# A change to a kernel

A Trainium2 kernel in raw Bass. Each change is traced through the code before it is run; then its result is given, and at the end why.

## The inputs

From the reference program:

~~~python
D_MODEL = 2048
BATCH = 1
SEQ = 256
DEPTH = 1
N_MEM = 256
NORM_EPS = 1e-6
SSD_WIDTH = D_MODEL // 2
SSD_HEAD_DIM = 64
SSD_HEADS = SSD_WIDTH // SSD_HEAD_DIM
SSD_GROUPS = 2
SSD_HEADS_PER_GROUP = SSD_HEADS // SSD_GROUPS
SSD_STATE = 128
SSD_CONV = 4
SSD_CHUNK = 128
SSD_CONV_DIM = SSD_WIDTH + 2 * SSD_GROUPS * SSD_STATE
SSD_IN = SSD_WIDTH + SSD_CONV_DIM + SSD_HEADS
RWKV_WIDTH = D_MODEL - SSD_WIDTH
RWKV_HEAD_DIM = 64
RWKV_HEADS = RWKV_WIDTH // RWKV_HEAD_DIM
RWKV_DECAY_RANK = 96
RWKV_AAA_RANK = 96
RWKV_GATE_RANK = 256
RWKV_IN = 3 * RWKV_WIDTH + RWKV_DECAY_RANK + RWKV_AAA_RANK + RWKV_GATE_RANK
RWKV_LN_EPS = 64e-5
MIX_WIDTH = SSD_WIDTH + RWKV_WIDTH
D_IN = SSD_IN + RWKV_IN
XATTN_HEADS = 4
XATTN_HEAD_DIM = D_MODEL // XATTN_HEADS
D_FF = 4 * D_MODEL
GRID_W = 64
CTX_LEN = 256
D_MIX = D_MODEL
HEAD_DIM = 128
NA_WIDTH = D_MIX // 2
NA_HEADS = NA_WIDTH // HEAD_DIM
NA_KH = 8
NA_KW = 16
FN_WIDTH = D_MIX // 4
FN_GROUPS = 4
HY_ORDER = 2
HY_BANDS = 16
def setup_inputs(seed=0):
    out = dict(first_inputs(seed))
    for name, value in second_inputs(seed + 1).items():
        if name != "x":
            out[name + "_2"] = value
    return out
def setup_inputs(seed=0):
    import zlib
    import numpy as np
    out = dict(_drawn_inputs(seed))
    spreads = {}
    factors = {'norm_mix_g': 2.709,
     'ssd_conv_b': 6.753,
     'ssd_norm_g': 4.999,
     'rwkv_w2': 7.308,
     'rwkv_a0': 4.184,
     'rwkv_k_k': 4.581,
     'rwkv_k_a': 3.123,
     'rwkv_ln_w': 8.0,
     'rwkv_ln_b': 8.0,
     'norm_x_g': 8.0,
     'norm_mem_g': 8.0,
     'norm_ffn_g': 3.398,
     'final_norm_g': 2.852,
     'norm1_g_2': 8.0,
     'norm2_g_2': 21.844,
     'na_rpb_2': 64.0,
     'hy_conv_b_2': 40.078,
     'hy_b1_2': 7.274,
     'hy_b2_2': 8.0,
     'hy_freq_2': 8.0,
     'hy_bias_2': 8.0,
     'mix_norm_g_2': 35.392,
     'ffn_conv_b_2': 24.304,
     'final_norm_g_2': 20.679}
    for name, (base, spread) in spreads.items():
        noise = np.random.default_rng([zlib.crc32(name.encode()), seed]).standard_normal(out[name].shape)
        drawn = base * np.exp(spread * noise) if base else spread * noise
        out[name] = jnp.asarray(drawn.astype(out[name].dtype))
    for name, factor in factors.items():
        out[name] = (out[name] * factor).astype(out[name].dtype)
    return out
~~~

## The kernel

This version passes the check below. Parts that the changes do not touch are left out, as marked.

~~~python
from contextlib import ExitStack
from itertools import accumulate, islice
import concourse.bass as bass
from concourse import mybir
F32 = mybir.dt.float32
F32R = mybir.dt.float32r
ACT = mybir.ActivationFunctionType
ALU = mybir.AluOpType
AX_X = mybir.AxisListType.X
ADD, SUB, MUL, MAX, MIN = ALU.add, ALU.subtract, ALU.mult, ALU.max, ALU.min
P = 128
T = 256
# ... lines 13 to 29 left out
COLS = [("norm_mix_g", 16), ("conv_w", 48), ("conv_b", 12), ("ssd_g", 8), ("ssd_d", 8), ("dt_bias", 1),
# ... lines 31 to 35 left out
MATS = ["ident", "ones", "bones"]
MATS1 = ["cm", "l1", "t1", "t2", "t4", "t8", "t16", "t32", "strict", "incl"]
def offsets(items):
    out, at = {}, 0
# ... lines 40 to 46 left out
    def up(self, *points):
        self.n += self.by
        for point in points:
            self.points[point] = self.n
        return self.sem, self.by
    def at(self, *point):
        return self.sem, self.points.get(point[0] if len(point) == 1 else point, self.by)
# ... lines 54 to 133 left out
def bc(ap, axis, shape):
    return ap.unsqueeze(axis).to_broadcast(shape)
def build(nc, A_, out):
    top = ExitStack()
    with top:
# ... lines 139 to 142 left out
        def landing(name):
            return count(name, 16)
        def scope(side="left"):
            st = ExitStack()
            return st, lambda name, shape, dt=F32: st.enter_context(nc.sbuf_tensor(name, shape, dt, side=side))
        base, new = scope()
        PSUM = top.enter_context(nc.psum_tensor("psum", [P, 8, 512], F32))
        landing_places, place = scope()
        WRAW = [place(f"wraw{i}", [P, CS]) for i in range(NR)]
        landing_places.close()
        WLO = [new(f"wlo{i}", [P, CS], F32R) for i in range(NR)]
        WHI = [new(f"whi{i}", [P, CS], F32R) for i in range(NH)]
        off, npk = offsets(COLS)
        PK = new("pk", [P, npk])
        MT = new("mats", [P, len(MATS) * P])
        MOD = new("mod", [P, 96, 2])
        GS = new("gs", [P, 3, 16])
        SF = new("sf", [P, 31, 2])
        CB = new("comb", [P, 2])
        ident, ones, bones = (MT[:, i * P:(i + 1) * P] for i in range(3))
        s1, new = scope()
        HX = new("h1", [P, 16, 2 * T], F32R)
        HH, HL = HX[:, :, 0:T], HX[:, :, T:2 * T]
        sm, new = scope()
        M1 = new("m1", [P, len(MATS1) * P + 2 * T])
        m1 = {n: M1[:, i * P:(i + 1) * P] for i, n in enumerate(MATS1)}
        rm128 = M1[:, len(MATS1) * P:len(MATS1) * P + T]
        RS2 = rm128
        rm64 = M1[:, len(MATS1) * P + T:len(MATS1) * P + 2 * T]
        YS = new("ys", [P, 8, T])
        RC2 = new("rc2", [P, 4])
        MO0 = new("mo_0", [P, CN])
# ... lines 175 to 181 stand in the diff
        TM1 = new("tm1", [P, 8, T])
        sx.close()
        sp, new = scope()
        HF = new("hf", [P, 2, 2048])
        SPEC0 = new("spec", [P, 2, 2, 2, 512])
        DF0 = new("dft0", [P, 2, 2, T])
        ZT = new("zt", [33, T])
        FW1 = new("hw1", [33, 64])
        FW2 = new("hw2", [64, 64])
        FW3 = new("hw3", [64, 2048])
        WN = new("win", [P, 2, 2, 512])
        HD = new("hd", [64, 3, T])
        sp.close()
        rk, new = scope("right")
# ... lines 196 to 202 stand in the diff
        CBM = new("cbm", [P, 4, P])
        E = new("e", [P, 16, P])
        XD = new("xd", [P, 2, 1024])
        BM = new("bm", [P, 2, P])
        ST = new("st", [P, 2, 512])
        YK = new("yk", [P, 2, 1024])
# ... lines 209 to 214 stand in the diff
        TM2 = new("tm2", [P, 8, T])
        sx.close()
        sx, new = scope("right")
        new("still_used", [P, 16, T])
        MX = new("mem0", [P, 16, T])
        sx.close()
        sx, new = scope()
        LD, RT = (new(n, [P, 4, T]) for n in ("rld", "rrt"))
        BT, KT, VT, AT = (new(n, [P, 2, 512]) for n in ("rbt", "rkt", "rvt", "rat"))
        CC, IC, KK = (new(n, [P, 4, T]) for n in ("rc", "ric", "rkk"))
        LA, MB, MK, XI = (new(n, [P, 2, 512]) for n in ("rla", "rmb", "rmk", "rxt"))
        SR, EP = (new(n, [P, 2, T]) for n in ("rs", "rep"))
        TW = new("rtw", [96, T])
        PCE = new("rpce", [P, 4, 4])
        OK = new("romka", [P, 8])
        X4 = new("rx4", [P, 4, 512])
        STG = new("stage", [P, 2, 512])
        RING = [t.rearrange("p (a t) -> p a t", t=T) for t in (VT[:, 0, :], VT[:, 1, :], AT[:, 0, :])]
        SQR, RN, KM = (t[:, :, :].rearrange("p a n -> p (a n)").rearrange("p (j t) -> p j t", t=T) for t in (LA, MB, MK))
        B2, K2R = SQR, KM
        G2 = CC[:, :, :].rearrange("p a t -> p (a t)").rearrange("p (k n) -> p k n", k=2)
        M1C = M1[:, 0:len(MATS1) * P].rearrange("p (i t) -> p i t", t=P)
        mask = {n: M1C[:, i, 0:64] for i, n in enumerate(["eye"] + MATS1[1:])}
        sx.close()
        sm.close()
        rk.close()
        xt, new = scope("right")
        XT = new("xt", [P, 16, T])
        r0, new = scope("right")
        GX = new("g", [P, 16, 2 * T], F32R)
        GH, GL = GX[:, :, 0:T], GX[:, :, T:2 * T]
        s4, new = scope()
        TM = new("tm4", [P, 8, T])
        ACC = new("acc4", [P, T])
        AC2 = new("acc4b", [P, T])
# ... lines 250 to 252 left out
        s5, new = scope()
# ... lines 254 to 258 left out
        r1, new = scope("right")
        CH = new("chi", [P, 16, T], F32R)
        CL = new("clo", [P, 16, T], F32R)
        s5, new = scope()
# ... lines 263 to 268 left out
        kv, new = scope()
        K2 = new("k2", [P, 8, 512])
        V2 = new("v2", [P, 4, 1024])
        s6, new = scope()
# ... lines 273 to 281 left out
        s7, new = scope()
# ... lines 283 to 288 left out
        s8, new = scope()
# ... lines 290 to 293 left out
        s6.close()
        kv.close()
        AB = K2[:, 0:4, :].rearrange("p a n -> p (a n)").rearrange("p (q g t) -> p q g t", q=2, t=T)
        ZK, Q1 = K2[:, 4:6, :], K2[:, 6:8, :]
        YF = V2[:, 0:2, :].rearrange("p a (c n) -> p a c n", c=2)
        Q3 = V2[:, 2, :].rearrange("p (c n) -> p c n", c=2)
        s4, new = scope()
        TMA = new("tma", [P, 8, T])
        ACA = new("acca", [P, T])
        SQA = new("sqa", [P, 2, T])
        RSA = new("rsa", [P, 2, T])
        FX = new("h2", [P, 11, 2 * T], F32R)
        FH, FL = FX[:, :, 0:T], FX[:, :, T:2 * T]
        GA = new("ga", [P, 11, T])
        GP = new("gp", [P, 4, T + 2])
        CV = new("cv", [P, 2, T])
        UB = new("ub", [P, 4, T])
        KXD = nc.dram_tensor("kx_scratch", (P, 16, T), F32).ap()
        VXD = nc.dram_tensor("vx_scratch", (P, 2, 2048), F32).ap()
        SPD = nc.dram_tensor("spec_scratch", (P, 4096), F32).ap()
        def col(name, j=0, rows=P):
            return PK[0:rows, off[name] + j:off[name] + j + 1]
        def cols_of(name, j, n):
            return PK[:, off[name] + j:off[name] + j + n]
        w_in = [landing(f"chunk{i}") for i in range(NR)]
        hi, lo, mm = count("hi"), count("lo"), count("mm")
        ev_a, ev_v = count("evac_act"), count("evac_dve")
        ada = Stage(count, "ada")
# ... lines 322 to 328 stand in the diff
        d_xt, d_kx, d_cx, d_ms, d_df, d_fc, d_sp, d_out = (landing(n) for n in ("xt", "kx", "cx", "ms", "df", "fc", "sp", "out"))
        d_bi = [landing("bi0"), landing("bi1")]
        fills = count("fills")
        chunks, blocks_made, plain, summed = [], [], set(), {}
        def chunk(w, k0, k, m, c0, n):
            chunks.append((A_[w][(k0 + k) * P:(k0 + k + m) * P, c0:c0 + n].rearrange("(k p) n -> p k n", p=P), m, n))
            return len(chunks) - 1, k, m
        def plan(name, w, k0, kt, spans, by, together=1):
            PL[name] = []
            for group in [spans[:together]] + [[span] for span in spans[together:]]:
                ck = min(CS // group[0][1], 4)
                ids = [[] for _ in group]
                for (c0, n), mine in zip(group, ids):
                    PL[name].append((len(blocks_made), c0, n, mine))
                    blocks_made.append(by)
                for k in range(0, kt, ck):
                    m = min(ck, kt - k)
                    for (c0, n), mine in zip(group, ids):
                        mine.append(chunk(w, k0, k, m, c0, n))
                        yield
        def in_order(blocks):
            return sorted((i, bi, ci, g, n, k0, m, ids) for bi, (g, c0, n, ids) in enumerate(blocks)
                          for ci, (i, k0, m) in enumerate(ids))
        def cols(a, b, step=CN):
            return [(c, min(step, b - c)) for c in range(a, b, step)]
        def plan_ada(name, a, b):
            PL[name] = []
            for n in range(a, b):
# ... lines 357 to 517 left out
        def gemm_tok_p(e, blocks, lhs, need):
            for bi, (g, c0, n, ids) in enumerate(blocks):
                for i, k0, m in ids:
# ... lines 521 to 526 left out
                    for r, (XH, XL, sl) in enumerate(lhs):
                        o = tok_tile(g, r, n)
                        for kk in range(m):
                            k = k0 + kk
                            last = i == ids[-1][0] and kk == m - 1
                            e.matmul(o, XH[:, k, sl], w_hi[:, kk, 0:n], start=k == 0 and r * n % 512 == 0, stop=False,
                                     skip_group_check=True)
                            e.matmul(o, XL[:, k, sl], w_hi[:, kk, 0:n], start=False, stop=False, skip_group_check=True)
                            x = e.matmul(o, XH[:, k, sl], w_lo[:, kk, 0:n], start=False, stop=last, skip_group_check=True)
# ... lines 536 to 556 left out
        def ada_first_a(e):
            for g in range(4):
                e.dma_start(X0[:, 4 * g:4 * g + 4, :], A_["x"][:, 4 * g:4 * g + 4, :]).then_inc(*d_x0[g].up("all"))
            e.dma_start(MT[:, :], A_["mats"]).then_inc(*d_mt.up("all"))
            sf = SF[:, :, :].rearrange("p k m -> p m k")
            e.wait_ge(*d_pk.at("all"))
            e.activation(sf[:, 0, 0:16], cols_of("c", 0, 16), ACT.Silu)
            e.activation(sf[:, 1, 0:16], cols_of("c_ctx", 0, 16), ACT.Silu).then_inc(*ada.a.up("sf"))
        def ada_first_v(e):
            e.wait_ge(*d_mt.at("all"))
            e.reduce_max(CB[:, :], ident.rearrange("p (c r) -> p r c", r=32)[:, 0:2, :], AX_X).then_inc(*ada.v.up("comb"))
# ... lines 568 to 609 left out
        def modulation_v(e, n):
            e.wait_ge(*ada.p.at("mod", n))
            e.tensor_tensor(MOD[:, 4 * n:4 * n + 4, :], PSUM[:, ada_bank(n), 0:8].rearrange("p (n c) -> p n c", c=2),
                            bc(cols_of("ada_b", 4 * n, 4), 2, [P, 4, 2]), ADD).then_inc(*ada.v.up(("mod", n)))
# ... lines 614 to 743 left out
        def normed_v(e, s, src, tmp, rs, H, L, gain, shift):
# ... lines 745 to 748 left out
            for g in range(4):
# ... lines 750 to 752 left out
                if shift:
                    x = e.tensor_tensor(t, src[:, 4 * g:4 * g + 4, :], bc(rs, 1, [P, 4, T]), MUL)
# ... lines 755 to 805 left out
        def x_high(e, g):
            e.wait_ge(*d_x0[g].at("all"))
# ... lines 808 to 815 left out
        def mem_landed(e):
            e.wait_ge(*d_mem.at("all"))
# ... lines 818 to 827 left out
        def load_filters(e):
            e.dma_start(ZT[:, :], A_["zt"]).then_inc(*d_h1.up())
            e.dma_start(FW1[:, :], A_["hy_w1"]).then_inc(*d_h1.up())
            e.dma_start(FW2[:, :], A_["hy_w2"]).then_inc(*d_h1.up("all"))
            e.dma_start(FW3[:, :], A_["hy_w3"]).then_inc(*d_h3.up())
            e.dma_start(WN[:, :, :, :].rearrange("p a b t -> p (a b t)"), A_["win"]).then_inc(*d_h3.up("all"))
            e.dma_start(DF0[:, :, :, :].rearrange("p a b t -> p (a b t)"), A_["dft"][:, 0:1024]).then_inc(*d_df0.up("all"))
        def spectrum_g(e):
# ... lines 836 to 840 left out
            e.dma_start(SPD, SPEC0[:, :, :, :, :].rearrange("p a b c n -> p (a b c n)")).then_inc(*d_spec.up("all"))
        def spectrum_p(e):
            d = [HD[:, i, :] for i in range(3)]
            yield
            for layer, (wt, rhs) in enumerate(((FW1, ZT[:, :]), (FW2, d[2]))):
                if layer == 0:
                    e.wait_ge(*d_h1.at("all"))
# ... lines 848 to 853 left out
            e.wait_ge(*d_h3.at("all"))
# ... lines 855 to 862 left out
            e.wait_ge(*d_df0.at("all"))
# ... lines 864 to 876 left out
        def spectrum_v(e):
            d = [HD[:, i, :] for i in range(3)]
            yield
            for layer, bias in enumerate(("hy_b1", "hy_b2")):
                e.wait_ge(*spt.p.at("layer", layer))
                e.tensor_scalar(d[0], PSUM[0:64, 6 + layer, 0:T], col(bias, rows=64), col("hy_freq", rows=64), ADD,
# ... lines 883 to 905 left out
                yield
                yield
        def spectrum_a(e):
            d = [HD[:, i, :] for i in range(3)]
            yield
            for layer in range(2):
                e.wait_ge(*spt.v.at("turned", layer))
                if layer:
                    e.wait_ge(*spt.p.at("layer", 1))
                e.activation(d[2], d[0], ACT.Sin).then_inc(*spt.a.up(("sin", layer)))
                yield
            for n in range(4):
                yield
            for o in range(2):
                yield
                for ri in range(2):
                    for f in range(2):
                        e.wait_ge(*spt.p.at("spec", o, ri, f))
                        x = e.activation(SPEC0[:, o, ri, f, :], PSUM[:, 4 + 2 * ri + f, :], ACT.Copy)
                    x.then_inc(*spt.a.up(("spec", o, ri)))
                    yield
        def ssd_evac_v(e, g, q, t, what):
            e.wait_ge(*mm.at("tile", g, q))
            if t == 0:
                e.wait_ge(*fn.v.at("rs"))
            ps = tile_of(g, q)
            if t < 8:
                x = e.tensor_tensor(ZZ[:, t, :], ps, RS1[:, :], MUL)
# ... lines 934 to 940 stand in the diff
                e.wait_ge(*ev_v.at("ssd", t))
                e.activation(ZZ[:, t, :], ZZ[:, t, :], ACT.Silu).then_inc(*ssd.a.up(("gate", t)))
        def rwkv_evac_v(e, g, q, t, what):
            e.wait_ge(*mm.at("tile", g, q))
            if t == 0:
                e.wait_ge(*fills.at("zpad"))
            e.tensor_tensor(U(t), tile_of(g, q), RS1[:, :], MUL).then_inc(*ev_v.up((what, g), ("rwkv", t)))
        CONV = [8, 9, 10, 11] + list(range(8))
        def ssd_v(e):
            e.wait_ge(*ev_v.at("ssd", 20))
            e.wait_ge(*fills.at("xpad"))
            for n, j in enumerate(CONV):
                b = AC[:, j % 2, :]
                if n > 1:
                    e.wait_ge(*ssd.a.at("xs", n - 2))
                e.tensor_scalar(b, XB[:, j, 3:T + 3], col("conv_w", 36 + j), None, MUL).then_inc(*ssd.v.up())
                for i in (2, 1, 0):
                    e.wait_ge(*ssd.v.now())
                    e.scalar_tensor_tensor(b, XB[:, j, i:i + T], col("conv_w", 12 * i + j), b, MUL, ADD).then_inc(*ssd.v.up(("conv", n)))
                yield
            d = [DT[0:16, i, :] for i in range(4)]
            e.tensor_scalar(d[0], d[0], col("dt_bias", rows=16), None, ADD).then_inc(*ssd.v.up())
            e.wait_ge(*ssd.v.now())
            e.scalar_tensor_tensor(d[1], d[0], -1.0, d[0], MUL, MAX).then_inc(*ssd.v.up("abs"))
            yield
            yield
            e.wait_ge(*ssd.a.at("ln"))
            e.scalar_tensor_tensor(d[0], d[0], 0.0, d[1], MAX, ADD).then_inc(*ssd.v.up())
            e.wait_ge(*ssd.v.now())
            e.tensor_scalar(d[3], d[0], d[2][:, 0:1], -1.0, MUL, MUL).then_inc(*ssd.v.up())
            e.wait_ge(*ssd.v.now())
            e.wait_ge(*d_m1.at("all"))
# ... lines 973 to 983 stand in the diff
                e.wait_ge(*ssd.p.at("xt", c))
                if c == 0:
                    e.wait_ge(*ssd.v.at("cst"))
                e.tensor_tensor(XD[:, c, :].rearrange("p (h d) -> p h d", d=64),
                                PSUM[:, 4 + 2 * c:6 + 2 * c, :].rearrange("p b (h d) -> p (b h) d", d=64),
                                bc(DTT[:, c, :], 2, [P, 16, 64]), MUL).then_inc(*ssd.v.up(("xd", c)))
                yield
            for c in range(2):
                csb = PSUM[:, 4:8, :].rearrange("p b (h l) -> p (b h) l", l=P)
                e.wait_ge(*ssd.p.at("csb", c))
                if c == 0:
                    e.tensor_tensor(DE[:, 0, :], csb[:, :, 127], CST[:, 0, :], SUB).then_inc(*ssd.v.up("de"))
                else:
                    e.wait_ge(*ssd.p.at("yd", 0))
                for b in range(4, 8):
                    h4 = slice(4 * b - 16, 4 * b - 12)
                    e.tensor_tensor(E[:, h4, :], csb[:, h4, :], bc(CST[:, c, h4], 2, [P, 4, P]), SUB).then_inc(*ssd.v.up(("seg", c, b)))
                    e.wait_ge(*ssd.v.now())
                    e.tensor_scalar(E[:, h4, :], E[:, h4, :], 0.0, None, MIN).then_inc(*ssd.v.up(("neg", c, b)))
                    yield
                for q in range(4):
                    e.wait_ge(*ssd.a.at("exp", c, 4 + q))
                    e.tensor_tensor(E[:, 4 * q:4 * q + 4, :], E[:, 4 * q:4 * q + 4, :], bc(CBM[:, 2 * c + q // 2, :], 1, [P, 4, P]),
                                    MUL).then_inc(*ssd.v.up(("el", c, q)))
                    if q % 2:
                        yield
                if c == 0:
                    e.wait_ge(*ssd.a.at("de"))
                    e.tensor_tensor(XE.rearrange("p (h d) -> p h d", d=64), XD[:, 0, :].rearrange("p (h d) -> p h d", d=64),
                                    bc(DE[:, 0, :], 2, [P, 16, 64]), MUL).then_inc(*ssd.v.up("xe"))
# ... lines 1014 to 1035 stand in the diff
                                MUL).then_inc(*ssd.v.up(("gated", g)))
                yield
            yield
            for g in range(2):
                yield
                e.wait_ge(*ssd.a.at("rg", g))
                e.reciprocal(RGS[:, g, :], RGS[:, g, :]).then_inc(*ssd.v.up())
                e.wait_ge(*ssd.v.now())
                for j in range(4 * g, 4 * g + 4):
# ... lines 1045 to 1050 stand in the diff
                e.activation(XB[:, j, 3:T + 3], AC[:, j % 2, :], ACT.Silu, bias=col("conv_b", j)).then_inc(*ssd.a.up(("xs", n)))
                yield
            d = [DT[0:16, i, :] for i in range(4)]
            e.activation(d[2][:, 0:1], col("a_log", rows=16), ACT.Exp)
            e.wait_ge(*ssd.v.at("abs"))
            e.activation(d[1], d[1], ACT.Exp, scale=-1.0).then_inc(*ssd.a.up())
            yield
            e.wait_ge(*ssd.a.now())
# ... lines 1059 to 1064 stand in the diff
            yield
            yield
# ... lines 1067 to 1074 stand in the diff
                    e.activation(E[:, h4, :], E[:, h4, :], ACT.Exp).then_inc(*ssd.a.up(("exp", c, b)))
                    yield
                yield
                yield
                if c == 0:
                    yield
                    for g in range(2):
                        e.wait_ge(*ssd.p.at("st", g))
                        e.activation(ST[:, g, :], PSUM[:, 4 + g, :], ACT.Copy).then_inc(*ssd.a.up(("st", g)))
                yield
                if c == 0:
                    e.wait_ge(*ssd.p.at("yd", 0))
                    e.activation(YK[:, 0, :], PSUM[:, 6:8, :].rearrange("p b n -> p (b n)"), ACT.Copy).then_inc(*ssd.a.up("yk"))
                yield
            yield
            for g in range(2):
                e.wait_ge(*ssd.v.at("gated", g))
                e.activation(ZZ[:, 4 * g:4 * g + 4, :], YS[:, 4 * g:4 * g + 4, :], ACT.Square).then_inc(*ssd.a.up(("zsq", g)))
                yield
            for g in range(2):
                e.wait_ge(*ssd.p.at("ss", g))
                e.activation(RGS[:, g, :], PSUM[:, 4 + g, 0:T], ACT.Sqrt, bias=col("eps6"), scale=1.0 / 512).then_inc(*ssd.a.up(("rg", g)))
            yield
            yield
            yield
        def psum_of_ssd_read(e):
            e.wait_ge(*ssd.a.end())
            e.wait_ge(*ssd.v.end())
        def ssd_p(e):
            for n in range(12):
                yield
            d = [DT[0:16, i, :] for i in range(4)]
            yield
            yield
# ... lines 1109 to 1122 stand in the diff
                x = e.transpose(PSUM[:, 6, g * 128:g * 128 + 128], XB[:, 8 + g, 3:131], ident)
            x.then_inc(*ssd.p.up("bm"))
# ... lines 1125 to 1149 stand in the diff
                yield
                yield
                if c == 0:
                    yield
                    e.wait_ge(*ssd.v.at("xe"))
                    for g in range(2):
                        e.matmul(PSUM[:, 4 + g, :], BM[:, g, :], XE[:, g * 512:g * 512 + 512], start=True,
# ... lines 1157 to 1181 stand in the diff
            for g in range(2):
                e.wait_ge(*ssd.a.at("zsq", g))
                for i in range(4):
                    x = e.matmul(PSUM[:, 4 + g, 0:T], ones, ZZ[:, 4 * g + i, :], start=i == 0, stop=i == 3)
                x.then_inc(*ssd.p.up(("ss", g)))
            yield
            yield
            yield
        def row(j):
            return (j + 2) % 28
        def UU(a, b):
            return RK[:, row(a):row(a) + b - a, 1:T + 1]
        def U(j):
            return RK[:, row(j), 1:T + 1]
        def two(b):
            return PSUM[:, b:b + 2, :].rearrange("p b (j t) -> p (b j) t", t=T)
        def flat(t):
            return t.rearrange("p a t -> p (a t)")
        LEVELS = (2, 4, 8, 16, 32)
        def m8(n):
            return bc(mask[n], 1, [P, 8, 64])
        def m24(n):
            return bc(bc(mask[n], 1, [P, 4, 64]), 1, [P, 2, 4, 64])
        def by8(t):
            return t.rearrange("p (h t) -> p h t", t=64)
        def by24(t):
            return t.rearrange("p (b j t) -> p b j t", b=2, t=64)
        def both_banks(tq, half):
# ... lines 1210 to 1222 left out
        def load_w2(e, hf):
            c = slice(512 * hf, 512 * hf + 512)
            e.dma_start(BT[0:96, 0, :], A_["rw2"][:, c]).then_inc(*d_w2.up())
            e.dma_start(KT[0:96, 0, :], A_["ra2"][:, c]).then_inc(*d_w2.up(("half", hf)))
        def mixing_g(e):
            e.tensor_tensor(M1C[:, 1:10, 0:64], M1C[:, 1:10, 0:64], M1C[:, 1:10, 64:128], ADD).then_inc(*rw.g.up())
            e.tensor_tensor(M1C[:, 0, 0:64], ident[:, 0:64], ident[:, 64:128], ADD).then_inc(*rw.g.up("masks"))
# ... lines 1230 to 1234 left out
        def half_g(e, hf):
            c0, p0 = 512 * hf, 4 * hf
            rr, kq = UU(p0, p0 + 4), UU(8 + p0, 12 + p0)
            pce = bc(PCE[:, :, :], 3, [P, 4, 4, 64])
# ... lines 1239 to 1266 left out
            e.dma_start(G2, A_["rg2"].rearrange("(k p) n -> p k n", p=P)[:, :, c0:c0 + 512]).then_inc(*d_g2.up(("half", hf)))
# ... lines 1268 to 1273 left out
            if hf:
                e.wait_ge(*rw.p.at("s3", 1))
                e.dma_start(XT[:, :, :], A_["x"]).then_inc(*d_xt.up("all"))
            yield f"half{hf}"
        def pair_g(e, hf, tq):
# ... lines 1279 to 1293 left out
            e.tensor_tensor(EP[:, tq, :].rearrange("p (j c) -> p j c", c=64), bc(mask["eye"], 1, [P, 4, 64]),
                            bc(PCE[:, :, 1 + tq], 2, [P, 4, 64]), MUL).then_inc(*rw.g.up(("ep", *t.key)))
# ... lines 1296 to 1425 left out
        def half_a(e, hf):
# ... lines 1427 to 1452 left out
            e.activation(LD[:, :, :], LD[:, :, :], ACT.Exp).then_inc(*rw.a.up(("eld", hf)))
            yield 0.5
            e.activation(RT[:, :, :], CC[:, :, :], ACT.Exp).then_inc(*rw.a.up(("rt", hf)))
            e.activation(CC[:, :, :], CC[:, :, :], ACT.Exp, scale=-1.0).then_inc(*rw.a.up(("ec", hf)))
# ... lines 1457 to 1521 left out
        def to_heads(e, bank, src, what):
            for half in range(2):
                if half:
                    e.wait_ge(*rw.p.at(what, "left"))
                for j in (half, 2 + half):
                    r = slice(32 * j, 32 * j + 32)
                    for q in range(2):
                        at = 32 * j + 16 * q
                        x = e.matmul(PSUM[64 * q:64 * q + 64, bank + j // 2, T * half:T * half + T], ident[r, at:at + 1].to_broadcast([32, 64]),
# ... lines 1531 to 1617 left out
        def pair_p(e, hf, tq):
# ... lines 1619 to 1622 left out
            def turned(b, src, name, swapped=False):
                for j in range(4):
                    if swapped and j % 2:
                        for c in range(2):
                            ts = slice(128 * tq + 64 * c, 128 * tq + 64 * c + 64)
                            x = e.matmul(PSUM[64 - 64 * c:128 - 64 * c, b, 128 * j:128 * j + 128], src[:, j, ts], ident, start=True,
                                         stop=True)
                    else:
                        x = e.transpose(PSUM[:, b, 128 * j:128 * j + 128], src[:, j, tsl], ident)
# ... lines 1632 to 1642 left out
            def one(b, h, c, left, left_at, right, right_at, at, rows, out):
                r, o = (c ^ rows, c ^ out) if h // 2 % 2 else (c, c)
                return e.matmul(PSUM[64 * o:64 * o + 64, b, at:at + 64], cell(left, r, left_at(h)), cell(right, r, right_at(h)),
                                start=True, stop=True)
            def by_parity(half, left, left_at, right, right_at, rows, out):
                for i in range(4):
                    for b, j in ((0, i // 2 * 2), (1, i // 2 * 2 + 1)):
                        q = i % 2
                        for c in range(2):
                            x = one(b0 + b, 2 * j + q, c, left, left_at, right, right_at, T * half + 128 * q + 64 * (j // 2), rows, out)
# ... lines 1653 to 1747 left out
        def xv_evac_a(e, g, r, bi, n, what):
# ... lines 1749 to 1753 left out
            e.dma_start(VXD[:, r, n * bi:n * bi + n], stage(u)).then_inc(*d_stg[u % 4].up(("vx", u), "all"))
        def mixed_of(g):
            return YS[:, 4 * g:4 * g + 4, :] if g < 2 else UU(4 * g - 8, 4 * g - 4)
# ... lines 1757 to 1798 left out
        def factor_p(e, name, acc, bank=4, key="acc"):
# ... lines 1800 to 1814 left out
        def xhead_p(e, hd):
            for st in range(2):
                u = 2 * hd + st
                e.wait_ge(*ev_v.at("q", 4 * hd + 3))
                if u == 0:
                    e.wait_ge(*d_kx.at("all"))
# ... lines 1821 to 1828 left out
            for st in range(2):
# ... lines 1830 to 1832 left out
                for m in range(2):
                    x = e.transpose(PSUM[:, 4 + st, 128 * m:128 * m + 128], p[:, 128 * m:128 * m + 128], ident)
# ... lines 1835 to 1868 left out
        def xhead_a(e, hd):
            if hd == 0:
                product_done(e, "out")
            for st in range(2):
# ... lines 1873 to 1877 left out
                e.activation(TM[:, u % 4, :], PSUM[:, 4 + st, 0:T], ACT.Exp, bias=s[:, 1:2], scale=XSC,
# ... lines 1879 to 1910 left out
            e.scalar_tensor_tensor(r, r, 0.0, RS[:, 0, :], MAX, MUL).then_inc(*ev_v.up(("up", i, t)))
# ... lines 1912 to 1983 left out
        def v2_evac_a(e, half, g, r, bi, n, what):
            e.wait_ge(*mm.at("tile", g, r))
            e.activation(V2[:, 2 * half + r, n * bi:n * bi + n], tok_tile(g, r, n), ACT.Copy).then_inc(*ev_a.up((what, g), ("v2", half)))
# ... lines 1987 to 1994 left out
        def na_g(e, h):
            if h == 0:
                product_done(e, "v2x")
                e.dma_start(MS[:, :, :].rearrange("p a t -> p (a t)"), A_["namask"]).then_inc(*d_ms.up("all"))
            if h > 1:
                e.wait_ge(*nat.v.at("s", 2 * (h - 2) + 1))
            e.dma_start(BI[:, h % 2, :, :], A_["bias"][h].rearrange("(a p) t -> p a t", p=P)).then_inc(*d_bi[h % 2].up(("head", h)))
            if h == 0:
                e.wait_ge(*d_ms.at("all"))
# ... lines 2004 to 2011 left out
        def na_scores_p(e, u):
            h = u // 2
            if u == 0:
                e.wait_ge(*ev_a.at("v2", 1))
                e.wait_ge(*ev_a.at("k2", 0))
                e.wait_ge(*ev_a.at("v2", 0))
# ... lines 2018 to 2022 left out
        def na_turn_p(e, u):
# ... lines 2024 to 2026 left out
            for k in range(4):
                x = e.transpose(PSUM[:, 5, 128 * k:128 * k + 128], weights_of(u)[:, 128 * k:128 * k + 128], ident)
# ... lines 2029 to 2081 left out
        def na_exp_a(e, u):
            p, s = weights_of(u), SM6[:, u % 8, :]
            e.wait_ge(*nat.v.at("m", u))
            e.activation(p, p, ACT.Exp, bias=s[:, 1:2], accum_out=s[:, 2:3]).then_inc(*nat.a.up(("e", u)))
# ... lines 2086 to 2112 left out
        def fourier_p(e):
            for g in range(4):
                if g == 0:
                    e.wait_ge(*d_fc.at("all"))
# ... lines 2117 to 2254 left out
        def hyena_p(e):
            yield from idle(4)
            for o in range(2):
# ... lines 2258 to 2261 left out
                for tq in range(2):
                    for j in range(4):
                        x = e.transpose(PSUM[:, 4 + tq, 128 * j:128 * j + 128], HY[:, j, 1 + 128 * tq:129 + 128 * tq], ident)
                    x.then_inc(*hyn.p.up(("zt", o, tq)))
                    yield
                for ri in range(2):
                    e.wait_ge(*(hyn.a.at("zk", o, 1)))
                    if o == 0 and ri == 0:
                        e.wait_ge(*d_df.at("all"))
# ... lines 2271 to 2306 left out
        def second_v(e, lo_to):
# ... lines 2308 to 2314 left out
            def four(g):
                if g > 1:
                    e.wait_ge(*(sn.v.at("lo1", 3) if g == 2 else sn.v.at("lo", g - 2)))
                e.tensor_tensor(tmp2(g), XT[:, 4 * g:4 * g + 4, :], bc(RSA[:, 0, :], 1, [P, 4, T]), MUL).then_inc(*sn.v.up(("scaled", g)))
# ... lines 2319 to 2404 left out
        def sync(e):
            e.dma_start(PK[:, :], A_["pack"]).then_inc(*d_pk.up("all"))
# ... lines 2407 to 2417 left out
        def tensor(e):
            side = Side(then(lambda e: e.wait_ge(*d_mt.at("all")), e), sums_p(e, fn, TM1, False, 0.3), idle(1), spectrum_p(e))
# ... lines 2420 to 2507 left out
        def vector(e):
# ... lines 2509 to 2512 left out
            side = Side(then(ada_first_v, e), sums_v(e, fn, RS1[:, :], None, 0.3), then(fn.ended, e), spectrum_v(e))
# ... lines 2514 to 2533 left out
            e.wait_ge(*d_xt.at("all"))
# ... lines 2535 to 2625 left out
        def scalar(e):
# ... lines 2627 to 2631 left out
            side = Side(idle(1), sums_a(e, fn, X0, TM1, RS1[:, :], None, 0.3), then(fn.ended, e), spectrum_a(e))
# ... lines 2633 to 2635 left out
            e.wait_ge(*d_spec.at("all"))
# ... lines 2637 to 2676 left out
            side = Side(idle(6), norm_a(e, ctx, CX, TM, RS[:, 1, :], "eps6", CH, lambda j: GS[:, 0, j:j + 1],
                                        lambda j: MOD[:, j, 1:2], lambda e: e.wait_ge(*d_cx.at("all"))))
# ... lines 2679 to 2730 left out
            made(product)
            for t in range(13, 16):
                squares_a(e, "out2", t, ACA[:, :], SQA, "acc")
            e.wait_ge(*sn.v.at("gain"))
            second_a(e, hi_to)
            for i in range(4):
                for _ in stream(e, hi_to, 3, PL[f"ga{i}"], lambda e, g, q, t, what: gate_evac_a(e, i, g, q, t, what),
                                lambda e, t: gate_post_a(e, i, t)):
                    pass
                for _ in stream(e, hi_to, 3, PL[f"uu{i}"], lambda e, g, q, t, what: uu_evac_a(e, i, g, q, t, what), lambda e, t: uu_post_a(e, i, t),
                                lambda e, ci: ci < 1 and gate_post_a(e, i, 10)):
                    pass
                for _ in stream(e, hi_to, 3, PL[f"dd{i}"], None,
                                (lambda e, t: squares_a(e, "dd3", t, ACA[:, :], SQA, "acc")) if i == 3 else None,
                                lambda e, ci: ci < 1 and uu_post_a(e, i, 10)):
                    pass
            for t in range(14, 16):
                squares_a(e, "dd3", t, ACA[:, :], SQA, "acc")
            factor_a(e, "dd3", RSA[:, 0, :])
        def gpsimd(e):
            ada_first_g(e)
            e.wait_ge(*d_x0[3].at("all"))
            load_filters(e)
            sums_g(e, fn, TM1)
            fn.ended(e)
            spectrum_g(e)
            spt.ended(e)
            e.wait_ge(*d_spec.at("all"))
# ... lines 2759 to 2765 stand in the diff
            load_w2(e, 0)
            sums_g(e, mem, TM2)
            mixing_g(e)
            mem.ended(e)
            side = Side(half_g(e, 0), half_g(e, 1))
            side.rest()
            rw.ended(e)
            mx.ended(e)
            e.wait_ge(*ada.p.at("mod", NA0 - 1))
            for landed_all in d_stg:
                e.wait_ge(*landed_all.at("all"))
            e.dma_start(KX[:, :, :], KXD).then_inc(*d_kx.up())
            e.dma_start(VX[:, :, :], VXD).then_inc(*d_kx.up("all"))
            for t in range(16):
                squares_g(e, "out", t, ACC[:, :], SQ2, "acc")
            for t in range(16):
                squares_g(e, "xo", t, ACC[:, :], SQ2, "acc")
            xat.ended(e)
            e.dma_start(CX[:, :, :], A_["ctx"]).then_inc(*d_cx.up("all"))
            for _ in norm_g(e, ctx, TM):
                pass
            for t in range(16):
                both_squares_g(e, t)
            e.wait_ge(*ada.v.at("mod", 23))
            e.memset(HY[:, :, 0:1], 0.0).then_inc(*fills.up())
            e.memset(HY[:, :, T + 1:T + 2], 0.0).then_inc(*fills.up("hpad"))
            for h in range(8):
                for _ in na_g(e, h):
                    pass
            nat.ended(e)
            e.dma_start(DF[:, :, :, :].rearrange("p a b t -> p (a b t)"), A_["dft"]).then_inc(*d_df.up("all"))
            e.dma_start(FC[:, :], A_["fft"]).then_inc(*d_fc.up("all"))
# ... lines 2798 to 2829 left out
def _layout(inp):
# ... lines 2831 to 2846 left out
    parts = {
        "norm_mix_g": cols(a["norm_mix_g"]), "conv_w": tiles(a["ssd_conv_w"][0, :, 0]), "conv_b": cols(a["ssd_conv_b"]),
        "ssd_g": cols(a["ssd_norm_g"]), "ssd_d": cols(np.repeat(a["ssd_d"][0], 64)), "dt_bias": padded(a["ssd_dt_bias"]),
# ... lines 2850 to 2867 left out
    m1 = [c >= r, level(r, c, 1)] + [level(c, r, s) for s in (1, 2, 4, 8, 16, 32)] + [same & (r < c), same & (r <= c)]
    t = np.arange(256)
    m1 += [np.broadcast_to(t % 128 != 0, (128, 256)), np.broadcast_to(t % 64 != 0, (128, 256))]
    d["mats1"] = np.concatenate(m1, axis=1).astype(f)
    d["comb"] = np.array([[1, 0], [0, 1], [1, 0], [0, 1]], f)
    d["sel"] = np.repeat(np.eye(16), 128, axis=1).astype(f)
# ... lines 2874 to 2885 left out
    cl, sl = np.cos(w * (np.outer(t, t) % 256)), np.sin(w * (np.outer(t, t) % 256))
# ... lines 2887 to 2889 left out
    d["fft"] = np.ascontiguousarray(np.concatenate([km(cl * n), km(-sl * n), cd, sd], axis=1).astype(f))
# ... lines 2891 to 2928 left out
~~~

## The check

Each version is built for the chip and then run in the instruction-level simulator with its race detector on. The run must end, and the outputs must be finite and agree with the reference within bounds. A version can fail by a data race, a semaphore race, a deadlock, NaN or inf, wrong values, a read of memory that it has not written, or a refusal by the build. The simulator fills memory that was never written with NaN and refuses most reads of bytes that still belong to an earlier tile.

## Change 1, to the kernel above

~~~diff
--- before.py
+++ after.py
@@ -175,7 +175,7 @@
         sb, new = scope()
         ZZ = new("zz", [P, 8, T])
         XB = new("xb", [P, 12, T + 3])
-        DT = new("dt", [16, 4, T])
+        DT = new("dt", [P, 4, T])
         RS1 = new("rs1", [P, T])
         sx, new = scope()
         X0 = new("x0", [P, 16, T])
@@ -196,7 +196,6 @@
         RK = new("rk", [P, 28, T + 1])
         sc, new = scope()
         AC = new("cacc", [P, 2, T])
-        SEL = new("sel", [16, 16 * P])
         DTT = new("dtt", [P, 2, 16])
         CST = new("cst", [P, 2, 16])
         DE = new("de", [P, 2, 16])
@@ -209,6 +208,8 @@
         RGS = ST[:, :, 0:T]
         XE = YK[:, 1, :]
         CSR = DT[0:16, 1, :]
+        CSR4 = [DT[32 * r:32 * r + 16, 1, :] for r in range(4)]
+        ED = XD[:, 0, :].rearrange("p (j l) -> p j l", l=P)
         sc.close()
         sb.close()
         sx, new = scope()
@@ -322,7 +323,7 @@
         fn, spt, ssd, mem, rw, mx = (Stage(count, n) for n in ("fnorm", "spec", "ssd", "mem", "rwkv", "mix"))
         res, xat, ctx, ff1, sn = (Stage(count, n) for n in ("res", "xattn", "ctx", "ffn1", "norm2"))
         inn, nat, hyn, fou, mgd, ff2 = (Stage(count, n) for n in ("inner", "na", "hyena", "fourier", "merged", "ffn2"))
-        d_pk, d_mt, d_m1, d_sel = (landing(n) for n in ("pk", "mt", "m1", "sel"))
+        d_pk, d_mt, d_m1 = (landing(n) for n in ("pk", "mt", "m1"))
         d_x0 = [landing(f"x0_{g}") for g in range(4)]
         d_h1, d_h3, d_df0, d_spec, d_mem, d_w2, d_g2 = (landing(n) for n in ("h1", "h3", "df0", "spec", "mem", "w2", "g2"))
         d_stg = [landing(f"stg{i}") for i in range(4)]
@@ -934,7 +935,7 @@
             elif t < 20:
                 x = e.tensor_tensor(XB[:, t - 8, 3:T + 3], ps, RS1[:, :], MUL)
             else:
-                x = e.tensor_tensor(DT[:, 0, :], ps[0:16, :], RS1[0:16, :], MUL)
+                x = e.tensor_tensor(DT[0:16, 0, :], ps[0:16, :], RS1[0:16, :], MUL)
             x.then_inc(*ev_v.up((what, g), ("ssd", t)))
         def gate_a(e, t):
             if t < 8:
@@ -973,11 +974,11 @@
             e.tensor_tensor_scan(CSR, rm128[0:16, :], d[3], 0.0, MUL, ADD).then_inc(*ssd.v.up("csr"))
             yield
             e.wait_ge(*ssd.p.at("dtt"))
-            v2 = PSUM[:, 4, 0:64].rearrange("p (c a h) -> p c a h", c=2, a=2)
+            v2 = PSUM[:, 6, 256:320].rearrange("p (c a h) -> p c a h", c=2, a=2)
             e.tensor_copy(DTT[:, :, :], v2[:, :, 0, :])
             e.tensor_copy(CST[:, :, :], v2[:, :, 1, :]).then_inc(*ssd.v.up("cst"))
             e.wait_ge(*ssd.p.at("cb"))
-            e.tensor_tensor(CBM[:, :, :], PSUM[:, 5, :].rearrange("p (a l) -> p a l", l=P), bc(m1["cm"], 1, [P, 4, P]),
+            e.tensor_tensor(CBM[:, :, :], PSUM[:, 7, :].rearrange("p (a l) -> p a l", l=P), bc(m1["cm"], 1, [P, 4, P]),
                             MUL).then_inc(*ssd.v.up("cbm"))
             yield
             for c in range(2):
@@ -1014,22 +1015,22 @@
                     yield
                 yield
                 if c == 1:
+                    e.wait_ge(*ssd.a.at("ed"))
                     e.wait_ge(*ssd.p.at("yo"))
-                    e.tensor_tensor(YK[:, 1, :].rearrange("p (h d) -> p h d", d=64),
-                                    PSUM[:, 4:6, :].rearrange("p b (h d) -> p (b h) d", d=64), bc(DE[:, 1, :], 2, [P, 16, 64]),
+                    e.tensor_tensor(YK[:, 1, :], PSUM[:, 4:6, :].rearrange("p b n -> p (b n)"), ED.rearrange("p j l -> p (j l)"),
                                     MUL).then_inc(*ssd.v.up("yo"))
                     e.wait_ge(*ssd.v.now())
                     e.wait_ge(*ssd.p.at("yd", 1))
                     e.tensor_tensor(YK[:, 1, :], YK[:, 1, :], PSUM[:, 6:8, :].rearrange("p b n -> p (b n)"),
                                     ADD).then_inc(*ssd.v.up("yk"))
                 yield
+            e.wait_ge(*ssd.v.at("yk"))
+            e.wait_ge(*ssd.a.at("yk"))
             for g in range(2):
-                for b in (4 + 2 * g, 5 + 2 * g):
-                    e.wait_ge(*ssd.p.at("yt", b))
-                    for j in (2 * b - 8, 2 * b - 7):
-                        x = e.scalar_tensor_tensor(YS[:, j, :], XB[:, j, 3:T + 3], col("ssd_d", j),
-                                                   PSUM[:, b, (j % 2) * T:(j % 2) * T + T], MUL, ADD)
-                    x.then_inc(*ssd.v.up(("ys", b)))
+                for j in range(4 * g, 4 * g + 4):
+                    x = e.scalar_tensor_tensor(by_chunk(YS[:, j, :]), by_chunk(XB[:, j, 3:T + 3]), col("ssd_d", j),
+                                               YK[:, :, 128 * j:128 * j + 128], MUL, ADD)
+                x.then_inc(*ssd.v.up(("ys", g)))
                 e.wait_ge(*ssd.v.now())
                 e.wait_ge(*ssd.a.at("gate", 7))
                 e.tensor_tensor(YS[:, 4 * g:4 * g + 4, :], YS[:, 4 * g:4 * g + 4, :], ZZ[:, 4 * g:4 * g + 4, :],
@@ -1045,6 +1046,8 @@
                     x = e.scalar_tensor_tensor(YS[:, j, :], YS[:, j, :], col("ssd_g", j), RGS[:, g, :], MUL, MUL)
                 x.then_inc(*ssd.v.up(("done", g)))
             yield
+        def by_chunk(t):
+            return t.rearrange("p (c l) -> p c l", c=2)
         def ssd_a(e):
             for n, j in enumerate(CONV):
                 e.wait_ge(*ssd.v.at("conv", n))
@@ -1059,6 +1062,10 @@
             e.activation(d[1], d[1], ACT.Ln, bias=col("one", rows=16)).then_inc(*ssd.a.up("ln"))
             yield
             yield
+            e.wait_ge(*ssd.v.at("csr"))
+            for r in range(1, 4):
+                x = e.activation(CSR4[r], CSR, ACT.Copy)
+            x.then_inc(*ssd.a.up("rows"))
             e.wait_ge(*ssd.p.at("bm"))
             e.activation(BM[:, :, :], PSUM[:, 6, 0:256].rearrange("p (g n) -> p g n", g=2), ACT.Copy).then_inc(*ssd.a.up("bm"))
             yield
@@ -1067,8 +1074,13 @@
             for c in range(2):
                 if c == 0:
                     e.wait_ge(*ssd.v.at("de"))
-                    e.activation(DE[:, 0, :], DE[:, 0, :], ACT.Exp)
-                    e.activation(DE[:, 1, :], CST[:, 1, :], ACT.Exp).then_inc(*ssd.a.up("de"))
+                    e.activation(DE[:, 0, :], DE[:, 0, :], ACT.Exp).then_inc(*ssd.a.up("de"))
+                else:
+                    e.wait_ge(*ssd.p.at("csb", 1))
+                    for q in range(2):
+                        cs_q = PSUM[64 * q:64 * q + 64, 4:8, :].rearrange("p b (i r l) -> p (b i) r l", r=2, l=P)[:, :, q, :]
+                        x = e.activation(ED[64 * q:64 * q + 64, :, :], cs_q, ACT.Exp)
+                    x.then_inc(*ssd.a.up("ed"))
                 for b in range(4, 8):
                     h4 = slice(4 * b - 16, 4 * b - 12)
                     e.wait_ge(*ssd.v.at("neg", c, b))
@@ -1109,14 +1121,14 @@
             yield
             e.wait_ge(*ssd.v.at("csr"))
             for c in range(2):
-                e.transpose(PSUM[:, 4, 32 * c:32 * c + 16], d[0][:, 128 * c:128 * c + 128], ident[0:16, 0:16])
-                x = e.transpose(PSUM[:, 4, 32 * c + 16:32 * c + 32], CSR[:, 128 * c:128 * c + 128], ident[0:16, 0:16])
+                e.transpose(PSUM[:, 6, 256 + 32 * c:272 + 32 * c], d[0][:, 128 * c:128 * c + 128], ident[0:16, 0:16])
+                x = e.transpose(PSUM[:, 6, 272 + 32 * c:288 + 32 * c], CSR[:, 128 * c:128 * c + 128], ident[0:16, 0:16])
             x.then_inc(*ssd.p.up("dtt"))
             e.wait_ge(*ssd.a.at("xs", 3))
             for c in range(2):
                 for g in range(2):
                     sl = slice(3 + 128 * c, 131 + 128 * c)
-                    x = e.matmul(PSUM[:, 5, (2 * c + g) * 128:(2 * c + g) * 128 + 128], XB[:, 8 + g, sl], XB[:, 10 + g, sl],
+                    x = e.matmul(PSUM[:, 7, (2 * c + g) * 128:(2 * c + g) * 128 + 128], XB[:, 8 + g, sl], XB[:, 10 + g, sl],
                                  start=True, stop=True)
             x.then_inc(*ssd.p.up("cb"))
             for g in range(2):
@@ -1125,25 +1137,25 @@
             yield
             e.wait_ge(*ssd.a.at("xs", 11))
             for c in range(2):
-                if c == 0:
+                if c:
                     e.wait_ge(*ssd.v.at("cbm"))
-                else:
                     e.wait_ge(*ssd.a.at("bm"))
                 for j in range(8):
                     x = e.transpose(PSUM[:, 4 + 2 * c + j // 4, (j % 4) * 128:(j % 4) * 128 + 128],
                                     XB[:, j, 3 + 128 * c:131 + 128 * c], ident)
                 x.then_inc(*ssd.p.up(("xt", c)))
                 yield
-            e.wait_ge(*d_sel.at("all"))
+            e.wait_ge(*ssd.a.at("rows"))
             for c in range(2):
                 if c == 0:
                     e.wait_ge(*ssd.v.at("xd", 1))
                 else:
                     e.wait_ge(*ssd.a.at("yk"))
-                for h in range(16):
-                    b = 4 + h // 4
-                    x = e.matmul(PSUM[:, b, (h % 4) * 128:(h % 4) * 128 + 128], SEL[:, h * P:(h + 1) * P],
-                                 CSR[:, 128 * c:128 * c + 128], start=True, stop=True)
+                for i in range(4):
+                    for r in range(4):
+                        at = 32 * r + 4 * r + i
+                        x = e.matmul(PSUM[:, 4 + r, 128 * i:128 * i + 128], ident[32 * r:32 * r + 16, at:at + 1].to_broadcast([16, P]),
+                                     CSR4[r][:, 128 * c:128 * c + 128], start=True, stop=True)
                 x.then_inc(*ssd.p.up(("csb", c)))
                 for b in range(4, 8):
                     yield
@@ -1157,25 +1169,20 @@
                                  stop=True).then_inc(*ssd.p.up(("st", g)))
                 yield
                 e.wait_ge(*ssd.v.at("el", c, 3))
+                if c == 1:
+                    e.wait_ge(*ssd.a.at("ed"))
                 for h in range(16):
-                    b = 6 + h // 8
-                    x = e.matmul(PSUM[:, b, (h % 8) * 64:(h % 8) * 64 + 64], E[:, h, :], XD[:, c, h * 64:h * 64 + 64],
-                                 start=True, stop=True)
+                    q, j = h % 2, h // 2
+                    x = e.matmul(PSUM[64 * q:64 * q + 64, 6 + j // 4, 128 * (j % 4):128 * (j % 4) + 128], XD[:, c, 64 * h:64 * h + 64],
+                                 E[:, h, :], start=True, stop=True)
                 x.then_inc(*ssd.p.up(("yd", c)))
                 if c == 1:
                     e.wait_ge(*ssd.a.at("st", 1))
-                    for g in range(2):
-                        x = e.matmul(PSUM[:, 4 + g, :], XB[:, 10 + g, 131:259], ST[:, g, :], start=True, stop=True)
+                    for j in range(8):
+                        x = e.matmul(PSUM[:, 4 + j // 4, 128 * (j % 4):128 * (j % 4) + 128], ST[:, j // 4, 128 * (j % 4):128 * (j % 4) + 128],
+                                     XB[:, 10 + j // 4, 131:259], start=True, stop=True)
                     x.then_inc(*ssd.p.up("yo"))
                 yield
-            e.wait_ge(*ssd.v.at("yk"))
-            e.wait_ge(*ssd.a.at("yk"))
-            for b in range(4, 8):
-                for j in (2 * b - 8, 2 * b - 7):
-                    for c in range(2):
-                        x = e.transpose(PSUM[:, b, (j % 2) * T + 128 * c:(j % 2) * T + 128 * c + 128],
-                                        YK[:, c, 128 * j:128 * j + 128], ident)
-                x.then_inc(*ssd.p.up(("yt", b)))
             yield
             yield
             yield
@@ -2759,7 +2766,6 @@
             e.memset(XB[:, :, 0:3], 0.0).then_inc(*fills.up("xpad"))
             e.memset(RK[:, :, 0:1], 0.0).then_inc(*fills.up("zpad"))
             e.dma_start(M1[:, :], A_["mats1"]).then_inc(*d_m1.up("all"))
-            e.dma_start(SEL[:, :], A_["sel"]).then_inc(*d_sel.up("all"))
             e.wait_ge(*ssd.p.at("yd", 1))
             e.dma_start(MX[:, :, :], A_["mem"]).then_inc(*d_mem.up("all"))
             ssd.ended(e)
~~~

### Trace

1. The hunks, in order.
 - `DT` goes from 16 to 128 partitions, with the same bytes per partition.
 - `SEL` (8192 bytes per partition, left side) goes, so the later `sc` tensors move down.
 - `CSR4` names four 16-row windows of `DT[.., 1, :]`. `ED` aliases `XD[:, 0, :]`.
 - `d_sel` goes. The dt evacuation is sliced to rows 0:16.
 - In `ssd_v`, the dt/cs transposes are read from bank 6 columns 256:320 and CB from bank 7. The off-diagonal term is multiplied by `ED`. YS comes from `YK`, with no transposes.
 - In `ssd_a`, there are three copies ("rows"), and an Exp of banks 4-7 into `ED` ("ed").
 - In `ssd_p`, dtt goes to bank 6, cb to bank 7, "cbm" is awaited only at c=1, csb comes from four row groups, and yd and yo are computed transposed. "yt" goes.
 - In `gpsimd`, the SEL load goes.

2. Placement. `sc` opens with `scope()`, on the left behind `RS1`. It lies over `X0`, `HF` and `SPEC0`. Every `sc` tensor after `AC` is 8192 bytes lower. Could a late reader of `SPEC0` meet a new writer? `gpsimd` runs `spt.ended(e)` and `e.wait_ge(*d_spec.at("all"))` before the memset with `fills.up("xpad")`, and `ssd_v` starts with `e.wait_ge(*fills.at("xpad"))`. ScalarE waits on `d_spec` itself. Closed.
 At the other end, `MX` on the right is loaded after `yd 1`, while `ED` is now read later than that. `YK` lies above `XD` on the left side, was already live past `yd 1`, and has moved down. `MX` must miss `YK`, so it misses `XD`.

3. `CSR4`. Row 1 is `d[1]`. The last earlier reader is `scalar_tensor_tensor(d[0], ..., d[1], MAX, ADD)` on VectorE, then the scan writes `CSR` and raises "csr". ScalarE waits "csr", copies to partitions 32, 64 and 96, and raises "rows" on the third copy. The queue is strict FIFO. TensorE waits "rows" before csb. Window r=0 is `CSR` itself, written before "csr". All 16 rows of each window are written. Row starts 0/32/64/96 are the legal row tiles.
 Can the new wait deadlock? "csr" needs "ln", issued earlier on ScalarE, and `d_m1`. The old next wait, "bm", already needed "csr" through TensorE. No cycle.

4. csb values. r=0, i=0: `at`=0, bank 4, column 0, head 0. r=2, i=1: `at`=64+9=73 in rows 64:80, local row 9, head 9, bank 6, column 128. r=3, i=3: `at`=96+15=111 in rows 96:112, head 15, bank 7, column 384. Head h stays at bank 4+h//4, column 128*(h%4). The single one in each identity column selects that head, and the zero-step stationary operand has the form `to_heads` uses.
 The PSUM page warns against two row tiles in one bank. Here csb's row tile r writes only bank 4+r, so among the csb matmuls that hazard is absent. Every matmul starts and stops alone, so cleared bits hurt nothing.

5. `xt` c=0 writes banks 4 and 5 without waiting for "cbm". Are they still being read? DVE reads of dtt and CB moved to banks 6 and 7, and the c=1 pass waits "cbm" and "bm" before writing there. "cbm" follows "cst" on VectorE. Bank 7 is now written earlier, by cb: its prior reader in `spectrum_a` precedes ScalarE's "xs 3", which cb awaits. Closed on bytes.

6. Bank sharing around bm. After "dtt", VectorE reads bank 6, 256:320, while TensorE may write bank 6, 0:256 with `XB[:, 8 + g, 3:131]` transposes, and ScalarE then reads 0:256. No printed wait orders TensorE behind "cst". The bytes are disjoint, but the PSUM page says any two engines in one bank and quadrant at once collide on the chip. The older layout kept these in banks 4, 5 and 6. This is a real hardware hazard; whether the check's detector goes by bank or by bytes is not printed.
 The passing kernel bears on it. `gemm_tok_p` starts a bank with `r * n % 512 == 0`, so for n=256 two tiles share a bank, while evacuations wait `mm.at("tile", g, r)` per tile. That suggests same-bank, disjoint-byte overlap is accepted, but the increment lines are left out.

7. `ED`. ScalarE waits `csb 1`, then reads banks 4-7 on partitions 0:64 and 64:128. Who still reads `XD[:, 0]`? The `yd 0` matmuls and the "xe" product. TensorE waits "xe" before the state matmuls, and `csb 1` comes after `yd 0` on the same in-order engine. The write is safe.
 VectorE also waits `csb 1` and reads the same banks for `E`. Both only read, so no value is at stake in byte terms, but nothing separates them. It is the PSUM page's ScalarE-read against VectorE-read case, and the same question as step 6 stays open.
 Overwriters: yd 1 (banks 6, 7) and yo (banks 4, 5) both follow the new `ssd.a.at("ed")`, and "el" 3 covers VectorE's reads.
 Does that wait hang? "ed" needs `csb 1`, which needs "yk" on ScalarE, issued in the c=0 pass. No cycle.

8. `ED` layout. The view `(b i) r l`, index q, gives head 4b+2i+q on partitions 64q, with j=2b+i. Strides 512 and 256 merge. For head 13: bank 7, column 128, q=1, j=6. yd writes head 13 at partitions 64:128, bank 6+6//4=7, column 256, the j=6 slot. yo for j=6 writes bank 5, column 256, from `ST[:, 1, 256:384]`, whose halves are heads 12 and 13. All three agree.
 Moving operand `XB[:, 10 + 6//4, 131:259]` ends at the buffer's 259. Summing over s gives `XD^T E`, the transpose of the old product; `ST^T C` likewise. The exponential is of the same chunk-1 cumulative sum that `CST[:, 1, :]` held.

9. yo product: one PSUM input and one SBUF input, legal. It writes `YK[:, 1, :]`, the alias of `XE`, whose reader was the st matmul, long complete. "yo" is awaited with `now()` before the add, and "yk" before the YS loop. `DE[:, 1, :]` has no reader left in the printed code.

10. YS. `YK[:, :, 128j:128j+128]` is [P, 2, 128], matching `by_chunk` of a 256-wide row. `YK[:, 0, :]` comes from ScalarE's "yk", awaited. "ys" now has keys g, and `now()` follows before gating. The printed waits on "yt" went with its producer. `ss` writes banks 4/5 only after "zsq", which follows "gated" and so the PSUM reads that fill `YK`.

11. Shape and slice checks: `DT[0:16, 0, :]` matches `ps[0:16, :]`. `A_["sel"]` is merely unused. dtt columns end at 288+32=320, clear of bm's 0:256.

12. Weighing. Bytes, semaphore order, head mapping and aliases all hold. The one exposure is unordered same-bank access: VectorE against TensorE and ScalarE in bank 6, and ScalarE against VectorE reads in banks 4-7. If the detector flags banks, it fails as B at bank 6 first. The per-tile evacuations of shared banks in the passing kernel lean against that. The riskiest new access by bytes, the `ED` write over `XD[:, 0, :]`, is closed by `e.wait_ge(*ssd.p.at("csb", 1))`. The forecast is a pass, with B as the alternative.

Verdict before the run: it passes the check (chance of passing: 64 in 100).

### Result

The version failed with a data race.

~~~text
PsumBankConflict: PSUM bank conflict (core 0): DVE READ(psum) and the earlier PE WRITE(psum) both use PSUM bank 6, partitions 0-31, and nothing orders them: the earlier instruction is PE instruction #1360 and engine DVE is only synchronized with PE instructions through #1354.
Prior Instruction I-3787 :  PE Matmult out=[dt.float32@psum_set+3200:[[4096, 128], [1, 128]]] in=[dt.float32@mats_set:[[384, 128], [1, 128]], dt.float32@xb_set+2334:[[3108, 128], [1, 128]]] start_tensor_calc=True stop_tensor_calc=True is_transpose=True tile_size=(128, 128) tile_position=(0, 0)  update:S[s_ssd_pe]++1
Current Instruction I-23878 : DVE TensorCopy wait:S[s_ssd_pe]>=1 out=[dt.float32@dtt_set:[[32, 128], [1, 32]]] in=[dt.float32@psum_set+3328:[[4096, 128], [32, 2], [1, 16]]] 
~~~

## Trying a fix

Step 6 found it: the DVE TensorCopy at psum_set+3328 is the `DTT` read at bank 6, column 256; PE instruction #1360 at +3200 is the second bm transpose, beyond the synchronized #1354. Step 7's unordered ScalarE and VectorE reads of banks 4-7 need ordering too.

~~~diff
--- before.py
+++ after.py
@@ -975,5 +975,5 @@
             yield
             e.wait_ge(*ssd.p.at("dtt"))
-            v2 = PSUM[:, 6, 256:320].rearrange("p (c a h) -> p c a h", c=2, a=2)
+            v2 = PSUM[:, 4, 256:320].rearrange("p (c a h) -> p c a h", c=2, a=2)
             e.tensor_copy(DTT[:, :, :], v2[:, :, 0, :])
             e.tensor_copy(CST[:, :, :], v2[:, :, 1, :]).then_inc(*ssd.v.up("cst"))
@@ -1076,5 +1076,10 @@
                     e.wait_ge(*ssd.v.at("de"))
                     e.activation(DE[:, 0, :], DE[:, 0, :], ACT.Exp).then_inc(*ssd.a.up("de"))
-                else:
+                for b in range(4, 8):
+                    h4 = slice(4 * b - 16, 4 * b - 12)
+                    e.wait_ge(*ssd.v.at("neg", c, b))
+                    e.activation(E[:, h4, :], E[:, h4, :], ACT.Exp).then_inc(*ssd.a.up(("exp", c, b)))
+                    yield
+                if c == 1:
                     e.wait_ge(*ssd.p.at("csb", 1))
                     for q in range(2):
@@ -1082,9 +1087,4 @@
                         x = e.activation(ED[64 * q:64 * q + 64, :, :], cs_q, ACT.Exp)
                     x.then_inc(*ssd.a.up("ed"))
-                for b in range(4, 8):
-                    h4 = slice(4 * b - 16, 4 * b - 12)
-                    e.wait_ge(*ssd.v.at("neg", c, b))
-                    e.activation(E[:, h4, :], E[:, h4, :], ACT.Exp).then_inc(*ssd.a.up(("exp", c, b)))
-                    yield
                 yield
                 yield
@@ -1122,6 +1122,6 @@
             e.wait_ge(*ssd.v.at("csr"))
             for c in range(2):
-                e.transpose(PSUM[:, 6, 256 + 32 * c:272 + 32 * c], d[0][:, 128 * c:128 * c + 128], ident[0:16, 0:16])
-                x = e.transpose(PSUM[:, 6, 272 + 32 * c:288 + 32 * c], CSR[:, 128 * c:128 * c + 128], ident[0:16, 0:16])
+                e.transpose(PSUM[:, 4, 256 + 32 * c:272 + 32 * c], d[0][:, 128 * c:128 * c + 128], ident[0:16, 0:16])
+                x = e.transpose(PSUM[:, 4, 272 + 32 * c:288 + 32 * c], CSR[:, 128 * c:128 * c + 128], ident[0:16, 0:16])
             x.then_inc(*ssd.p.up("dtt"))
             e.wait_ge(*ssd.a.at("xs", 3))
@@ -1138,5 +1138,7 @@
             e.wait_ge(*ssd.a.at("xs", 11))
             for c in range(2):
-                if c:
+                if c == 0:
+                    e.wait_ge(*ssd.v.at("cst"))
+                else:
                     e.wait_ge(*ssd.v.at("cbm"))
                     e.wait_ge(*ssd.a.at("bm"))
~~~

Bank 4 holds only dtt until `xt` c=0, which now waits "cst"; bm keeps bank 6 and CB bank 7. `ED` is read after the last Exp, whose "neg" wait covers VectorE's reads. The yield counts stay. The "cst" wait sits where "cbm" stood in the passing kernel, so a deadlock is unlikely. A hidden second fault in the new layouts or in left-out bank users is the main risk. Chance of passing: 82 in 100.

The patched version failed with a data race.

~~~text
RaceCondition: Single-core race (core 0)
WRITE(mem0) without proper synchronization with prior op READ(st) which is PE instruction #1803, but this WRITE is only synchronized with PE instructions through #1802. The current op is SDMA packets on SWDGE queue 0 (qPoolDynamic) engines 0,1,2,3,4,5,6,7,8,9,10,11,12,13,14,15 (#8 on engine 0).
Prior Instruction I-4260 :  PE Matmult wait:S[s_ssd_act]>=31 out=[dt.float32@psum_set+2048:[[4096, 128], [1, 128]]] in=[dt.float32@xb_set+2721:[[3108, 128], [1, 128]], dt.float32@st_set:[[1024, 128], [1, 128]]] start_tensor_calc=True stop_tensor_calc=True tile_size=(128, 128) tile_position=(0, 0) 
[cut]
~~~

### A second try, on top of the first

The bank fault is gone; an SBUF fault that it hid now shows. The prior READ(st) is PE instruction #1803, the first yo matmul, with `XB` and `ST` operands into bank 4. The current WRITE(mem0) is the `MX` load in `gpsimd`, which waits only "yd" 1, through #1802. Deleting `SEL` moved `ST`, `XD` and `YK` down 8192 bytes, so `ST` now shares bytes with `MX`; step 2's placement argument fails. After "yd" 1, TensorE still reads `ST`, VectorE reads `ED` in `XD` and reads `YK` for YS, and `RGS` reuses `ST` until "done". A wait on "yo" would cover only the first. The load has to follow the whole stage, so it goes behind `ssd.ended(e)`, where `load_w2` already stands; putting the 8192 bytes back would keep the space the change freed.

~~~diff
--- before.py
+++ after.py
@@ -2770,6 +2770,6 @@
             e.dma_start(M1[:, :], A_["mats1"]).then_inc(*d_m1.up("all"))
             e.wait_ge(*ssd.p.at("yd", 1))
+            ssd.ended(e)
             e.dma_start(MX[:, :, :], A_["mem"]).then_inc(*d_mem.up("all"))
-            ssd.ended(e)
             load_w2(e, 0)
             sums_g(e, mem, TM2)
~~~

`ssd.ended(e)` likely covers the ends on all engines, hence every use of `ST`, `XD`, `YK` and `RGS`. No count changes. A deadlock would need an engine to await `d_mem` before finishing its ssd steps; the mem sums use `TM2`, placed after `sb` closes, so they likely follow the stage anyway. The left-out callers of `mem_landed` and another moved tensor remain the risks. Chance of passing: 85 in 100.

The patched version passed the check.

The pass bears out both causes; the patched version was not run on a chip. It cures both faults but gives up dtt's place in bank 6, the unawaited `xt` c=0 pass, and the `MX` load's overlap with the end of the stage. No run tested the later `ED` Exp alone. That `ssd.ended(e)` spans all engines was a guess at left-out lines. Two sentences of the tries need correcting. The moved Exp reads banks 4-7 and writes `ED`; `ED` itself is read by VectorE later. Putting the 8192 bytes back would give up the space that the change freed, not keep it.

## Why change 1 failed

Disjoint columns in PSUM do not excuse an unordered pair of two engines: the check goes by bank and partitions. Before the change dtt, cb and bm had banks 4, 5 and 6, and "cbm" was awaited before `xt` reused 4 and 5.

The second fault has the same form in SBUF: a load over bytes of another tile must follow every use of them, and moving a tile can put new bytes under the load. In the passing kernel the space that `SEL` took held `ST` clear of `MX`.

The sizes show more than the message does. `MX` is 16384 bytes per partition. It ended at or below the old `ST` and now reaches past the new start, 8192 bytes lower. `XD` and `BM` take the 9216 bytes below `ST`, so `MX` also covers part of `XD[:, 0, :]`, which is `ED`. `RGS` lies in `ST`, so those bytes stay in use until "done".

A chip would be exposed too. The Trainium skill's PSUM page says a TensorE write and a VectorE read at once in one bank and quadrant raise `PSUM_COLLISION`, even at disjoint columns, and can return wrong data.

The trace in hindsight. Step 6 found the exact pair, then discounted it. It inferred tolerance from `r * n % 512 == 0` and per-tile waits, without showing that a write and a read there are unordered, and step 12 rested the pass on that. The old 4/5/6 layout, which step 6 noted, pointed the other way.

Step 7 named a second overlap: ScalarE's `ED` Exp beside VectorE's "seg" reads of banks 4-7. The PSUM page counts reads against reads. The patched version lacks it, since the Exp now follows the waits on "neg" up to bank 7, each raised after its "seg" read. Whether the check would flag it was not tested.

Step 2's inference that `MX` "must miss `YK`, so it misses `XD`" is false. The passing kernel shows only that `MX` missed the old places of `YK` and `ST`. Both moved down, and a buffer can lie below `YK` and over `XD`. The first try left that claim unexamined, and its run then stopped at `ST`. Step 12 is false for the same reason where it says that bytes, semaphore order and aliases all hold and that same-bank access is the one exposure: the `MX` load was unordered against the later uses of `ST` and `ED`. The wait on `csb` 1 orders the `ED` write only after the earlier reads of `XD[:, 0, :]`, not against that load.

To carry over. When results are moved between PSUM banks, list for each bank × quadrant every engine's access and the wait between each cross-engine pair. Disjoint columns do not close a pair, and a wait on the first producer does not cover later writes to that bank. When an SBUF tile is deleted, lay out the moved tiles again beside every load that may cover them, and compare their last uses with that load's wait.
